# A change to a kernel

A Trainium2 kernel in raw Bass. Each change is traced through the code before it is run; then its result is given, and at the end why.

## The inputs

From the reference program:

~~~python
D_MODEL = 1024
BATCH = 1
SEQ = 512
DEPTH = 1
CHUNK = 64
EPS = 1e-6
D_MIX = D_MODEL
ATT_HEADS = 8
ATT_KV_HEADS = 2
ATT_HEAD_DIM = 64
ATT_REP = ATT_HEADS // ATT_KV_HEADS
WINDOW = 128
WIN_CHUNKS = WINDOW // CHUNK
ATT_WIDTH = ATT_HEADS * ATT_HEAD_DIM
KV_WIDTH = ATT_KV_HEADS * ATT_HEAD_DIM
SGU_WIDTH = D_MIX - ATT_WIDTH
SGU_GROUPS = 4
SGU_GROUP_DIM = SGU_WIDTH // SGU_GROUPS
SGU_LEN = 128
IN_WIDTH = ATT_WIDTH + 2 * KV_WIDTH + 2 * SGU_WIDTH
PEER_HEADS = 8
N_KEYS = 128
N_EXPERTS = N_KEYS * N_KEYS
PEER_TOPK = 16
D_KEY = 256
D_HALF = D_KEY // 2
PEER_TOKEN_BLOCK = 128
kernel_name = "hybrid_swa_sink_gmlp_peer_block"
_drawn_inputs = setup_inputs
def setup_inputs(seed: int = 0) -> dict:
    key = jax.random.key(seed)
    ks = jax.random.split(key, 20)
    D = D_MODEL
    nrm = lambda k, shape, s: jax.random.normal(k, shape, jnp.float32) * s
    gain = lambda k: 1.0 + nrm(k, (DEPTH, D), 0.05)
    return {
        "x": nrm(ks[0], (BATCH, SEQ, D), 1.0),
        "c": nrm(ks[1], (BATCH, D), 1.0),
        "w_ada": nrm(ks[2], (DEPTH, D, 6 * D), 0.5 * D ** -0.5),
        "b_ada": nrm(ks[3], (DEPTH, 6 * D), 0.01),
        "g_pre_mix": gain(ks[4]),
        "g_post_mix": gain(ks[5]),
        "g_pre_ffn": gain(ks[6]),
        "g_post_ffn": gain(ks[7]),
        "w_in": nrm(ks[8], (DEPTH, D, IN_WIDTH), D ** -0.5),
        "attn_sinks": nrm(ks[9], (DEPTH, ATT_HEADS), 1.0),
        "sgu_norm": 1.0 + nrm(ks[10], (DEPTH, SGU_WIDTH), 0.05),
        "sgu_w": nrm(ks[11], (DEPTH, SGU_GROUPS, SGU_LEN, SGU_LEN), SGU_LEN ** -0.5),
        "sgu_b": 1.0 + nrm(ks[12], (DEPTH, SGU_GROUPS, SGU_LEN), 0.1),
        "w_out": nrm(ks[13], (DEPTH, D_MIX, D), D_MIX ** -0.5),
        "peer_query": nrm(ks[14], (DEPTH, D, PEER_HEADS * D_KEY), D ** -0.5),
        "peer_keys": nrm(ks[15], (DEPTH, PEER_HEADS, 2, N_KEYS, D_HALF), D_HALF ** -0.5),
        "peer_down": nrm(ks[16], (DEPTH, N_EXPERTS, D), D ** -0.5),
        "peer_up": nrm(ks[17], (DEPTH, N_EXPERTS, D), D ** -0.5),
    }
def setup_inputs(seed=0):
    import zlib
    import numpy as np
    out = dict(_drawn_inputs(seed))
    spreads = {}
    factors = {'g_post_ffn': 4.136, 'attn_sinks': 4.288}
    for name, (base, spread) in spreads.items():
        noise = np.random.default_rng([zlib.crc32(name.encode()), seed]).standard_normal(out[name].shape)
        drawn = base * np.exp(spread * noise) if base else spread * noise
        out[name] = __import__('jax').numpy.asarray(drawn.astype(out[name].dtype))
    for name, factor in factors.items():
        out[name] = (out[name] * factor).astype(out[name].dtype)
    return out
~~~

## The kernel

This version passes the check below. Parts that the changes do not touch are left out, as marked.

~~~python
from contextlib import ExitStack
import concourse.bass as bass
from concourse import mybir
F32 = mybir.dt.float32
F32R = mybir.dt.float32r
U32 = mybir.dt.uint32
ALU = mybir.AluOpType
ACT = mybir.ActivationFunctionType
AXX = mybir.AxisListType.X
P = 128
D = 1024
T = 512
KT = D // P
NB = T // P
HEADS, KV_HEADS, HD = 8, 2, 64
CHUNK = 64
ATT = HEADS * HD
KVW = KV_HEADS * HD
SGU = D - ATT
GROUPS = SGU // P
IN_W = ATT + 2 * KVW + 2 * SGU
K_AT, V_AT = ATT, ATT + KVW
U_AT, SV_AT = ATT + 2 * KVW, ATT + 2 * KVW + SGU
PH = 8
TOPK = 16
KEYS = 128
TILES = KEYS
EPS = 1e-6
LOWEST = -3.0e38
ADA_COLUMN_A = [2, 3, 0, 1]
ADA_ROW_1 = [4, 5]
# ... lines 32 to 42 stand in the diff
BY_POOL, BY_ACT = 2, 2
GB = NB - 1
TD = GB * P
PICKS = PH * TOPK
ROWS_16, ROWS_4 = 3, 8
AT_4 = ROWS_16 * TOPK
AT_1 = AT_4 + (ROWS_4 - ROWS_16) * 4
# ... lines 50 to 64 left out
def rounds_plan():
    steps, late = [], 0
    for r in range(ROUNDS):
        a = EARLY + 2 * r
        quota = EARLY * (r + 1) // (ROUNDS + 1) - late
        for half in range(2):
            steps.append(("D", a + half))
            for _ in range((quota + 1 - half) // 2):
# ... lines 73 to 84 left out
ROWS_KEPT, ROWS_HEADS, ROWS_ROUNDS = 4, 3, 2
# ... lines 86 to 117 left out
class Chain:
    def __init__(self, eng, sem):
        self.eng, self.sem, self.base, self.n = eng, sem, 0, 0
    def mark(self, ins):
        ins.then_inc(self.sem, 1)
        self.n += 1
    def wait(self, but=0):
        self.eng.wait_ge(self.sem, self.base + self.n - but)
    def link(self, ins):
        self.mark(ins)
        self.wait()
class Region:
    def __init__(self, nc, start, limit):
        self.nc, self.at, self.limit = nc, start, limit
    def __call__(self, name, shape, dt=F32):
        size = 4
        for n in shape:
            size *= n
        t = self.nc.alloc_sbuf_tensor_at(name, [P] + list(shape), dt, offset=self.at)
        self.at += -(-size // 32) * 32
# ... lines 138 to 144 stand in the diff
            return ctx.enter_context(nc.semaphore(name))
        base, limit = -(-nc.sbuf_base // 32) * 32, nc.sbuf_usable_end
        kept = Region(nc, base, limit)
        ident = kept("ident", [P])
        iota = kept("iota", [P])
        ones = kept("ones", [P])
        columns = kept("columns", [VECS])
        modc_at = kept.at
        modc = kept("modc", [48])
        scale1 = kept("scale1", [KT])
        scale2 = kept("scale2", [KT])
        ssq = kept("ssq", [32])
        root = kept("root", [32])
        svsum = kept("svsum", [NB])
        x1 = kept("x1", [NB, D])
        gg2 = kept("gg2", [D])
        h2nat_at = kept.at
        h2nat = kept("h2nat", [D])
# ... lines 163 to 175 left out
        xn1 = Region(nc, catT_at, rest_at)("xn1", [NB, D])
        r = Region(nc, rest_at, limit)
        gg1 = r("gg1", [D])
        hT_at = r.at
        HTW = CHUNK + T
        hT = r("hT", [KT, HTW])
        w_in_at = r.at
        w_in_sb = r("w_in_sb", [KT, IN_W])
        ada_at = r.at
        ada = [r(f"ada{i}", [KT, 512]) for i in range(ADA_SLOTS)]
# ... lines 186 to 190 left out
        c_col = r("c_col", [KT])
        part = [r("part0", [2, 512])]
# ... lines 193 to 200 left out
        part += [r("part1", [2, 512])]
# ... lines 202 to 209 left out
        w_out_sb = r("w_out_sb", [KT, D])
# ... lines 211 to 217 left out
        gp1 = r("gp1", [D])
        gp2 = r("gp2", [D])
        xn2 = r("xn2", [NB, D])
# ... lines 221 to 231 left out
        rows_heads = [r(f"rows{i}", [D]) for i in range(ROWS_KEPT, ROWS_KEPT + ROWS_HEADS)]
# ... lines 233 to 261 left out
        rows = [r(f"rows{i}", [D]) for i in range(ROWS_KEPT)] + rows_heads
# ... lines 263 to 266 left out
        up = [r(f"up{i}", [D]) for i in range(1, SLOTS)]
        y = r("y", [D])
        r = Region(nc, hot_at, stage_at)
        uhi = [r("uhi0", [D], F32R)]
        ulo = [r("ulo0", [D], F32R)]
# ... lines 272 to 275 left out
        uhi += [r(f"uhi{i}", [D], F32R) for i in range(1, SLOTS)]
        ulo += [r(f"ulo{i}", [D], F32R) for i in range(1, SLOTS)]
        up = [r("up0", [D])] + up
# ... lines 279 to 282 left out
        rows += [r(f"rows{i}", [D]) for i in range(ROWS_KEPT + ROWS_HEADS, ROWS)]
        yn = [r(f"yn{i}", [D]) for i in range(2)]
        junk = r("junk", [D])
        bank = [ctx.enter_context(nc.psum_tensor(f"bank{i}", [P, 512], F32)) for i in range(8)]
# ... lines 287 to 290 left out
        ada_v = w_ada[0].rearrange("(k p) n -> p k n", p=P)
        w_in_v = w_in[0].rearrange("(k p) n -> p k n", p=P)
        w_out_v = w_out[0].rearrange("(k p) n -> p k n", p=P)
        wq_v = peer_query[0].rearrange("(k p) n -> p k n", p=P)
        down_v = down_t
        up_v = peer_up[0].rearrange("(n p) d -> n p d", p=P)
        def row(ap):
            return ap.broadcast_to([P] + list(ap.shape[1:]))
        def one(view, n):
            return view[bass.ds(n, 1)].rearrange("o p m -> (o p) m")
# ... lines 301 to 309 stand in the diff
        down_in = [sem(f"down_in{i}") for i in range(DOWNS)]
        gel_out = [sem(f"gel_out{i}") for i in range(2)]
        up_in = [sem(f"up_in{i}") for i in range(SLOTS)]
        gate_in = [[sem(f"gate_in{g}_{i}") for i in range(2)] for g in range(2)]
        gel_in = [sem(f"gel_in{i}") for i in range(SLOTS)]
        row_in = [sem(f"row_in{i}") for i in range(ROWS)]
        stored_part = [sem(f"stored_part{i}") for i in range(2)]
        out_done = sem("out_done")
        ident_ok, zeros_ok = sem("ident_ok"), sem("zeros_ok")
        pe_rows, pe_wT, pe_ada, pe_h1, pe_z = (sem(n) for n in ("pe_rows", "pe_wT", "pe_ada", "pe_h1", "pe_z"))
        pe_s, pe_pt, pe_o, pe_sgu, pe_mix = (sem(n) for n in ("pe_s", "pe_pt", "pe_o", "pe_sgu", "pe_mix"))
# ... lines 321 to 326 stand in the diff
        act_h2, act_wq, act_q, act_sc, act_gexp, act_pick, act_g = (
            sem(n) for n in ("act_h2", "act_wq", "act_q", "act_sc", "act_gexp", "act_pick", "act_g"))
        act_far, act_hit = sem("act_far"), sem("act_hit")
        act_away, act_hot = sem("act_away"), sem("act_hot")
        act_dhi, act_gelu, act_hn, act_g3 = (sem(n) for n in ("act_dhi", "act_gelu", "act_hn", "act_g3"))
# ... lines 332 to 339 stand in the diff
            sem(n) for n in ("dve_mix", "dve_x1", "dve_xn2", "dve_htmp", "dve_h2"))
        dve_half, dve_top, dve_pair, dve_sel, dve_bsub, dve_pick, dve_hot = (
            sem(n) for n in ("dve_half", "dve_top", "dve_pair", "dve_sel", "dve_bsub", "dve_pick", "dve_hot"))
        dve_dlo = sem("dve_dlo")
        dve_act, dve_alo, dve_ulo = sem("dve_act"), sem("dve_alo"), sem("dve_ulo")
        dve_ids, dve_row, dve_coef, dve_out = (sem(n) for n in ("dve_ids", "dve_row", "dve_coef", "dve_out"))
        pool_wq, pool_off, pool_hit, pool_hot, pool_own, pool_idx, pool = (
            sem(n) for n in ("pool_wq", "pool_off", "pool_hit", "pool_hot", "pool_own", "pool_idx", "pool"))
        block = ctx.enter_context(nc.Block())
        @block.sync
        def _(sp):
            sp.dma_start(vecs[ROW_C:ROW_C + KT, :], c.rearrange("o (k p) -> (o k) p", p=P)).then_inc(rows_in, 16)
            sp.dma_start(vecs[ROW_B:ROW_B + 48, :], b_ada.rearrange("o (k p) -> (o k) p", p=P)).then_inc(rows_in, 16)
            sp.dma_start(vecs[ROW_G1:ROW_G1 + KT, :], g_pre_mix.rearrange("o (k p) -> (o k) p", p=P)).then_inc(rows_in, 16)
            sp.dma_start(vecs[ROW_G2:ROW_G2 + KT, :], g_pre_ffn.rearrange("o (k p) -> (o k) p", p=P)).then_inc(rows_in, 16)
# ... lines 355 to 379 stand in the diff
            load_ada(7)
# ... lines 381 to 387 stand in the diff
            sp.dma_start(gp1[:], row(g_post_mix)).then_inc(gp_in, 16)
            sp.dma_start(gp2[:], row(g_post_ffn)).then_inc(gp_in, 16)
            sp.dma_start(keysT[:], keys_t).then_inc(keys_in, 16)
            def load_wq(h, s):
                sp.dma_start(wq[s][:], wq_v[:, :, bass.ds(h * 256 + s * P, P)]).then_inc(wq_in[s], 16)
            def load_down(n):
# ... lines 394 to 464 left out
            for kind, n in PLAN:
                if kind == "D":
# ... lines 467 to 481 left out
            for n, b in enumerate((GB, 0, 1, 2)):
                sp.wait_ge(dve_out, n + 1)
                sp.dma_start(out_v[b], x1[:, b, :]).then_inc(out_done, 16)
            sp.wait_ge(out_done, 16 * NB)
        @block.gpsimd
        def _(gp):
            gp.memset(ident[:], 0.0).then_inc(pool, 1)
            gp.memset(ones[:], 1.0).then_inc(ident_ok, 1)
# ... lines 490 to 492 left out
            gp.affine_select(out=ident[:], in_=ident[:], compare_op=ALU.not_equal, fill=1.0, base=0,
                             pattern=[[-1, P]], channel_multiplier=1).then_inc(ident_ok, 1)
            gp.wait_ge(ident_ok, 3)
            gp.memset(hT[:, :, 0:CHUNK], 0.0).then_inc(zeros_ok, 1)
            gp.wait_ge(zeros_ok, 1)
            gp.memset(kT[:, 0:CHUNK], 0.0).then_inc(zeros_ok, 1)
            gp.wait_ge(zeros_ok, 2)
            gp.memset(wT[CHUNK:P, :, 0:CHUNK], 0.0).then_inc(zeros_ok, 1)
# ... lines 501 to 513 left out
            def weigh_hits(h, s):
                gp.wait_ge(act_hit, 2 * h + s + 1)
                gp.wait_ge(dve_top, h + 1)
                gp.tensor_tensor(hit[s][:], hit[s][:],
                                 topf[h % 2][:, s].unsqueeze(2).broadcast_to([P, NB, TOPK, TOPK]),
                                 ALU.mult).then_inc(pool_hit, 1)
            def gather(n):
# ... lines 521 to 524 left out
                table = peer_down if n < PICKS else peer_up
                at = bass.IndirectOffsetOnAxis(ap=ids[:, n % PICKS:n % PICKS + 1], axis=0)
                gp.indirect_dma_start(rows[row_slot(n)][:], None, table[0], at).then_inc(row_in[row_slot(n)], 16)
# ... lines 528 to 558 left out
            def hot_rows(m, u):
# ... lines 560 to 562 left out
                ch.link(gp.tensor_copy(own[u][:], pickT[:, :, m * TB + TB - BY_POOL:m * TB + TB]))
                gp.nop(nofuse=True)
                for k in range(BY_POOL):
                    gp.tensor_scalar(gated1[u][:, TB - BY_POOL + k, :], iota[:], own[u][:, 0, k:k + 1], own[u][:, 2, k:k + 1],
                                     ALU.is_equal, ALU.mult).then_inc(pool_hot, 1)
# ... lines 568 to 580 left out
        @block.scalar
        def _(act):
            act.dma_start(sgw[:], sgu_w[0].rearrange("g i j -> i g j")).then_inc(sgw_in, 16)
            act.wait_ge(rows_in, 64)
            act.activation(vecs[0:KT, :], vecs[0:KT, :], ACT.Silu).then_inc(act_silu, 1)
            for b in range(NB):
                act.wait_ge(x_in[b], 16)
# ... lines 588 to 598 stand in the diff
                    act.wait_ge(pe_pt, 2 * b - 2)
                for s in range(2):
                    act.wait_ge(pe_s, 2 * b + s + 1)
                    act.activation(s_sb[b % 2][:, 4 * s:4 * s + 4, :].rearrange("p h k -> p (h k)"),
                                   bank[1 + s][:], ACT.Copy).then_inc(act_s, 1)
            def exps(b):
                act.wait_ge(dve_sub, 2 * b + 2)
# ... lines 606 to 619 left out
            for m in range(Z_JOBS):
                act.wait_ge(pe_z, m + 1)
                got = bank[Z_BANKS[m]]
                if m == Z_K:
                    act.activation(kT[:, CHUNK:], got[:], ACT.Copy).then_inc(act_z, 1)
                elif m < Z_V:
                    act.activation(qT[:, m - Z_Q, :], got[:], ACT.Copy, scale=HD ** -0.5).then_inc(act_z, 1)
                elif m < Z_SV:
                    dst = v if m == Z_V else vs
                    act.activation(dst[:].rearrange("p b n -> p (b n)"), got[:], ACT.Copy).then_inc(act_z, 1)
                elif m < Z_U:
                    act.activation(sv[:, m - Z_SV, :], got[:], ACT.Gelu, accum_out=svsum[:, m - Z_SV:m - Z_SV + 1]).then_inc(act_z, 1)
# ... lines 632 to 638 stand in the diff
                    scores_out(1)
                elif m == Z_SV + 2:
                    transposed_out(0)
                    exps(1)
                elif m == Z_SV + 3:
                    attended_out(0)
                    scores_out(2)
# ... lines 646 to 657 left out
                elif m == Z_U + 2:
                    transposed_out(2)
                    act.wait_ge(dve_ms, 2)
                    act.activation(root[:, 4:8], ssq[:, 4:8], ACT.Sqrt).then_inc(act_root, 1)
# ... lines 662 to 672 left out
            for b in range(NB):
# ... lines 674 to 677 left out
                act.wait_ge(dve_ms, 3 + 2 * b)
                act.activation(root[:, 8 + b:9 + b], ssq[:, 16 + b:17 + b], ACT.Sqrt).then_inc(act_root, 1)
                act.wait_ge(dve_x1, b + 1)
                act.activation(xn2[:, b, :], x1[:, b, :], ACT.Square, accum_out=ssq[:, 20 + b:21 + b]).then_inc(act_ss, 1)
                act.wait_ge(dve_ms, 4 + 2 * b)
                act.activation(root[:, 12 + b:13 + b], ssq[:, 20 + b:21 + b], ACT.Sqrt).then_inc(act_root, 1)
# ... lines 684 to 717 left out
            def hits(h):
                for s in range(2):
# ... lines 720 to 723 left out
                    act.activation(flat, flat, ACT.Relu, bias=ones[:, 0:1], scale=-1.0).then_inc(act_hit, 1)
# ... lines 725 to 762 left out
            def hot_rows(m, u):
                for k in range(TB - BY_ACT, TB):
                    act.activation(onehot2[u][:, k, :], iota[:], ACT.Abs, bias=pickT[:, 1, m * TB + k:m * TB + k + 1],
                                   scale=-1.0).then_inc(act_away, 1)
                act.wait_ge(act_away, BY_ACT * (m + 1))
                own = onehot2[u][:, TB - BY_ACT:, :]
                act.activation(own, own, ACT.Relu, bias=ones[:, 0:1], scale=-1.0).then_inc(act_hot, 1)
# ... lines 770 to 824 left out
            for k, (kind, n) in enumerate(PLAN):
                if kind == "D":
# ... lines 827 to 837 left out
            act.wait_ge(dve_ms, 2 + 2 * NB + 1)
            act.activation(root[:, 19:20], ssq[:, 27:28], ACT.Sqrt).then_inc(act_root, 1)
            for b in range(GB):
# ... lines 841 to 845 left out
                act.wait_ge(dve_ms, 2 + 2 * NB + 2 + b)
                act.activation(root[:, 16 + b:17 + b], ssq[:, 24 + b:25 + b], ACT.Sqrt).then_inc(act_root, 1)
        @block.vector
        def _(ve):
            ch = Chain(ve, dve)
            def mean_square(dst, src, width):
                return ve.tensor_scalar(dst, src, 1.0 / width, EPS, ALU.mult, ALU.add)
            ve.wait_ge(pe_rows, 1)
# ... lines 854 to 874 stand in the diff
            ch.link(ve.tensor_copy(wT[0:CHUNK, :, :], got[0:CHUNK]))
            ve.tensor_copy(wT[CHUNK:P, :, CHUNK:P], got[CHUNK:P, :, CHUNK:P]).then_inc(dve_wT, 1)
            multiply_ada(0)
# ... lines 878 to 886 stand in the diff
            def make_scale(dst, first, row_g):
                return ve.scalar_tensor_tensor(out=dst[:], in0=modc[:, first:first + KT], scalar=1.0,
# ... lines 889 to 903 stand in the diff
                half = gg[:, s * 512:s * 512 + 512]
                ve.tensor_tensor(half, bank[7][:], half, ALU.add).then_inc(dve_gg, 1)
            def softmax_front(b):
                s = s_sb[b % 2]
                sink = asink[b % 2]
                ve.wait_ge(act_s, 2 * b + 2)
                if b == 0:
                    ch.link(ve.memset(s[0:CHUNK, :, 0:CHUNK], LOWEST))
                ch.link(ve.tensor_reduce(out=amax[:], in_=s[:], axis=AXX, op=ALU.max))
                ch.link(ve.tensor_tensor(amax[:], amax[:], sinks[:], ALU.max))
# ... lines 914 to 916 left out
            def softmax_back(b):
                s = s_sb[b % 2]
                ve.wait_ge(act_exp, 2 * b + 2)
                ch.link(ve.tensor_reduce(out=asum[:], in_=s[:], axis=AXX, op=ALU.add))
                ch.link(ve.tensor_tensor(asum[:], asum[:], asink[b % 2][:], ALU.add))
                ch.link(ve.reciprocal(asum[:], asum[:]))
                ve.tensor_tensor(s[:], s[:], asum[:].unsqueeze(2).broadcast_to([P, HEADS, P]), ALU.mult).then_inc(dve_p, 1)
            def spatial(g):
                ve.wait_ge(pe_sgu, g + 1)
                dst = catT[:, 4 + g, :]
                ch.link(ve.tensor_tensor(dst.rearrange("p (b i) -> p b i", b=NB),
                                         bank[5 + g % 2][:].rearrange("p (b i) -> p b i", b=NB),
                                         sgub[:, g].unsqueeze(1).broadcast_to([P, NB, P]), ALU.add))
                ve.tensor_tensor(dst, dst, uT[:, g, :], ALU.mult).then_inc(dve_sgu, 1)
# ... lines 931 to 946 left out
            ve.wait_ge(act_z, Z_U)
            ch.link(ve.tensor_scalar(svsum[:], svsum[:], -1.0 / SGU, None, ALU.mult))
            for b in range(NB):
                ve.tensor_scalar(sv[:, b, :], sv[:, b, :], svsum[:, b:b + 1], None, ALU.add).then_inc(dve_center, 1)
# ... lines 951 to 954 left out
            mean_square(ssq[:, 4:8], ssq[:, 4:8], SGU).then_inc(dve_ms, 1)
            ve.wait_ge(act_root, 2)
            ch.link(ve.reciprocal(root[:, 4:8], root[:, 4:8]))
            for b in range(NB):
                ve.scalar_tensor_tensor(out=sv[:, b, :], in0=sv[:, b, :], scalar=root[:, 4 + b:5 + b], in1=sgun[:],
                                        op0=ALU.mult, op1=ALU.mult).then_inc(dve_vn, 1)
# ... lines 961 to 965 left out
            for gg, gp in ((gg1, gp1), (gg2, gp2)):
                ch.mark(ve.tensor_tensor(gg[:], gg[:], gp[:], ALU.mult))
            for b in range(NB):
                ve.wait_ge(act_ss, NB + 3 * b + 2)
                ch.link(ve.tensor_tensor(ssq[:, 16 + b:17 + b], ssq[:, 8 + 2 * b:9 + 2 * b], ssq[:, 9 + 2 * b:10 + 2 * b], ALU.add))
                mean_square(ssq[:, 16 + b:17 + b], ssq[:, 16 + b:17 + b], D).then_inc(dve_ms, 1)
                ve.wait_ge(act_root, 3 + 2 * b)
                ch.link(ve.reciprocal(root[:, 8 + b:9 + b], root[:, 8 + b:9 + b]))
                for s in range(2):
                    half = slice(s * 512, s * 512 + 512)
                    ve.scalar_tensor_tensor(out=xn2[:, b, half], in0=bank[1 + 2 * (b % 2) + s][:],
                                            scalar=root[:, 8 + b:9 + b], in1=gg1[:, half],
                                            op0=ALU.mult, op1=ALU.mult).then_inc(dve_mix, 1)
                ve.wait_ge(dve_mix, 2 * b + 2)
                ve.tensor_tensor(x1[:, b, :], x1[:, b, :], xn2[:, b, :], ALU.add).then_inc(dve_x1, 1)
                ve.wait_ge(act_ss, NB + 3 * b + 3)
                mean_square(ssq[:, 20 + b:21 + b], ssq[:, 20 + b:21 + b], D).then_inc(dve_ms, 1)
                ve.wait_ge(act_root, 4 + 2 * b)
                ch.link(ve.reciprocal(root[:, 12 + b:13 + b], root[:, 12 + b:13 + b]))
                ve.tensor_scalar(xn2[:, b, :], x1[:, b, :], root[:, 12 + b:13 + b], None, ALU.mult).then_inc(dve_xn2, 1)
            add_bias(SC2)
            add_bias(SH2)
            ch.wait()
            ch.link(make_scale(scale2, SC2, ROW_G2))
            for j in range(KT + 1):
                if j < KT:
# ... lines 992 to 995 left out
                    ve.tensor_scalar(htmp[j % 2][:], bank[3 + j % 4][:], scale2[:, j:j + 1],
                                     modc[:, SH2 + j:SH2 + j + 1], ALU.mult, ALU.add).then_inc(dve_htmp, 1)
# ... lines 998 to 1001 left out
            def stand_alone():
                ve.nop(nofuse=True)
            def after_the_list(b):
                if b % 2 == 0:
                    ch.wait(but=2)
                    stand_alone()
            def top16(values, found, places, between):
                for half in range(2):
                    k = slice(8 * half, 8 * half + 8)
                    for b in range(NB):
# ... lines 1012 to 1015 left out
                        ch.mark(ve.max(found(b)[:, k], values(b)))
                    for b in range(NB):
                        after_the_list(b)
                        ch.mark(ve.max_index(places(b)[:, k], found(b)[:, k], values(b)))
                    if half == 0:
                        for b in range(NB):
                            after_the_list(b)
                            ch.mark(ve.match_replace(out=values(b), in_to_replace=found(b)[:, k], in_values=values(b),
# ... lines 1024 to 1035 left out
            def row_op(n):
                k = row_slot(n)
                ve.wait_ge(row_in[k], 16 * row_use(n))
                if n < PICKS:
                    ve.scalar_tensor_tensor(out=rows[k][:], in0=rows[k][:], scalar=1.0, in1=h2nat[:], op0=ALU.mult,
                                            op1=ALU.mult, accum_out=dots[:, n:n + 1]).then_inc(dve_row, 1)
                elif n == PICKS:
                    ve.wait_ge(act_g3, 1)
                    ve.tensor_tensor(coef[:], gel3[:], gate3[:], ALU.mult).then_inc(dve_coef, 1)
                    ve.wait_ge(dve_coef, 1)
                    ve.tensor_scalar(y[:], rows[k][:], coef[:, 0:1], None, ALU.mult).then_inc(dve_row, 1)
                else:
                    ve.wait_ge(dve_row, n)
                    ve.scalar_tensor_tensor(out=y[:], in0=rows[k][:], scalar=coef[:, n - PICKS:n - PICKS + 1], in1=y[:],
                                            op0=ALU.mult, op1=ALU.add).then_inc(dve_row, 1)
            def select(h):
                ve.wait_ge(pool_hit, 2 * h + 2)
                for s in range(2):
                    ve.tensor_reduce(out=pick[:, s, :, h, :],
                                     in_=hit[s][:], axis=AXX, op=ALU.add).then_inc(dve_sel, 1)
            def expert_numbers(h):
# ... lines 1057 to 1059 left out
                ch.link(ve.scalar_tensor_tensor(out=number[:], in0=pick[:, 0, GB, h, :], scalar=float(KEYS),
                                                in1=pick[:, 1, GB, h, :], op0=ALU.mult, op1=ALU.add))
                ve.tensor_copy(ids[:, h * TOPK:(h + 1) * TOPK], number[:]).then_inc(dve_ids, 1)
            def sums(h, between):
                ch.wait()
                for at, a, a_end, wide in ((0, 0, ROWS_16, TOPK), (AT_4, ROWS_16, ROWS_4, 4), (AT_1, ROWS_4, TOPK, 1)):
                    tall = a_end - a
                    last = ve.tensor_tensor(
                        cand[:, :, at:at + tall * wide].rearrange("p b (i j) -> p b i j", i=tall),
                        top[:, 0, :, a:a_end].unsqueeze(3).broadcast_to([P, NB, tall, wide]),
                        top[:, 1, :, 0:wide].unsqueeze(2).broadcast_to([P, NB, tall, wide]), ALU.add)
                    if a_end < TOPK:
                        ch.mark(last)
                last.then_inc(dve_half, 1)
                ch.wait()
                ve.wait_ge(dve_half, h + 1)
                top16(lambda b: cand[:, b], lambda b: bests[:, b, :], lambda b: besti[:, b, :], between)
            def picks_of(h):
                ve.tensor_copy(topf[h % 2][:], topi[:]).then_inc(dve_top, 1)
                ch.wait()
                ch.mark(ve.tensor_copy(best[:, :, h, :], bests[:]))
                ch.mark(ve.tensor_single_scalar(pair[:, 0], besti[:], 4, op=ALU.logical_shift_right))
                ch.mark(ve.tensor_single_scalar(pair[:, 1], besti[:], 2, op=ALU.logical_shift_right))
                ch.mark(ve.tensor_copy(place[:], besti[:]))
                ch.wait()
                ch.link(ve.tensor_copy(pairf[h % 2][:], pair[:]))
                a, b = pairf[h % 2][:, 0], pairf[h % 2][:, 1]
                ch.link(ve.scalar_tensor_tensor(out=a, in0=b, scalar=float(ROWS_16 - AT_4 // 4), in1=a,
                                                op0=ALU.add, op1=ALU.max))
                ch.link(ve.scalar_tensor_tensor(out=a, in0=place[:], scalar=float(ROWS_4 - AT_1), in1=a,
                                                op0=ALU.add, op1=ALU.max))
                ch.link(ve.tensor_scalar(start[:], a, 4.0, float(AT_4 - 4 * ROWS_16), ALU.mult, ALU.add))
                ch.link(ve.scalar_tensor_tensor(out=start[:], in0=a, scalar=float(TOPK), in1=start[:],
                                                op0=ALU.mult, op1=ALU.min))
                ch.link(ve.scalar_tensor_tensor(out=start[:], in0=a, scalar=float(AT_1 - ROWS_4), in1=start[:],
                                                op0=ALU.add, op1=ALU.min))
                ve.tensor_tensor(b, place[:], start[:], ALU.subtract).then_inc(dve_pair, 1)
            for _ in range(IN_FRONT):
# ... lines 1098 to 1129 left out
            ch.link(ve.tensor_reduce(out=bsum[:], in_=best[:], axis=AXX, op=ALU.add))
            ch.link(ve.reciprocal(bsum[:], bsum[:]))
            ve.tensor_tensor(pick[:, 2], best[:], bsum[:].unsqueeze(3).broadcast_to([P, NB, PH, TOPK]),
                             ALU.mult).then_inc(dve_pick, 1)
# ... lines 1134 to 1139 left out
            ch.mark(ve.tensor_copy(gate3[:], pick[:, 2, GB].rearrange("p h k -> p (h k)")))
            expert_numbers(PH - 1)
            ve.wait_ge(act_pick, 3)
            def hot_rows(m, u):
# ... lines 1144 to 1147 left out
                for k in range(TB - BY_POOL):
                    ve.tensor_scalar(gated1[u][:, k, :], iota[:], pickT[:, 0, m * TB + k:m * TB + k + 1],
                                     pickT[:, 2, m * TB + k:m * TB + k + 1], ALU.is_equal, ALU.mult).then_inc(dve_hot, 1)
# ... lines 1151 to 1164 left out
            def activations(u):
# ... lines 1166 to 1175 left out
                ve.tensor_tensor(gelu[j][:].rearrange("p (w t) -> p w t", w=CHUNKS),
                                 got[:].rearrange("p (w t) -> p w t", w=CHUNKS),
                                 gate[g][k % 2][:, :, UPS[u] % GSET, :], ALU.mult).then_inc(dve_act, 1)
# ... lines 1179 to 1193 left out
            for k, (kind, n) in enumerate(PLAN):
# ... lines 1195 to 1199 left out
                if kind == "D" and n + 2 < TILES:
# ... lines 1201 to 1205 left out
            def residual(b, normed):
                ve.tensor_tensor(x1[:, b, :], x1[:, b, :], normed[:], ALU.add).then_inc(dve_out, 1)
            ve.wait_ge(act_ss, NB + 3 * NB + 1)
            mean_square(ssq[:, 27:28], ssq[:, 27:28], D).then_inc(dve_ms, 1)
            ve.wait_ge(act_root, 2 + 2 * NB + 1)
            ch.link(ve.reciprocal(root[:, 19:20], root[:, 19:20]))
            ch.link(ve.scalar_tensor_tensor(out=yn[0][:], in0=y[:], scalar=root[:, 19:20], in1=gg2[:],
                                            op0=ALU.mult, op1=ALU.mult))
            residual(GB, yn[0])
            for b in range(GB):
                ve.wait_ge(act_ss, NB + 3 * NB + 2 * b + 3)
                ch.link(ve.tensor_tensor(ssq[:, 24 + b:25 + b], ssq[:, 24 + b:25 + b], ssq[:, 28 + b:29 + b], ALU.add))
                mean_square(ssq[:, 24 + b:25 + b], ssq[:, 24 + b:25 + b], D).then_inc(dve_ms, 1)
                ve.wait_ge(act_root, 2 + 2 * NB + 2 + b)
                ch.link(ve.reciprocal(root[:, 16 + b:17 + b], root[:, 16 + b:17 + b]))
                if b:
                    ve.wait_ge(dve_out, b)
                for s in range(2):
                    half = slice(s * 512, s * 512 + 512)
                    ch.mark(ve.scalar_tensor_tensor(out=yn[(b + 1) % 2][:, half], in0=bank[1 + 2 * b + s][:],
                                                    scalar=root[:, 16 + b:17 + b], in1=gg2[:, half],
                                                    op0=ALU.mult, op1=ALU.mult))
                ch.wait()
                residual(b, yn[(b + 1) % 2])
        @block.tensor
        def _(pe):
            pe.wait_ge(act_silu, 1)
            pe.wait_ge(ident_ok, 3)
            pe.transpose(bank[7][:, 0:VECS], vecs[0:VECS, :], ident[0:VECS, 0:VECS]).then_inc(pe_rows, 1)
            pe.wait_ge(sgw_in, 16)
            for g in range(GROUPS):
# ... lines 1237 to 1268 stand in the diff
                for s in range(2):
                    side = slice(s * HD, (s + 1) * HD)
                    for j in range(4):
                        for q in range(2):
                            at = b * P + q * CHUNK
                            last = pe.matmul(bank[1 + s][q * CHUNK:(q + 1) * CHUNK, j * P:(j + 1) * P],
                                             qT[side, j, at:at + CHUNK], kT[side, at:at + P], start=True, stop=True)
                    last.then_inc(pe_s, 1)
            def transpose_probs(b):
# ... lines 1278 to 1280 left out
                for s in range(2):
                    for j in range(4):
                        last = pe.transpose(bank[3 + s][:, j * P:(j + 1) * P], s_sb[b % 2][:, 4 * s + j, :], ident[:])
                    last.then_inc(pe_pt, 1)
            def attend(b):
                pe.wait_ge(act_pt, 2 * b + 2)
                for h in range(HEADS):
                    for q in range(2):
                        last = pe.matmul(bank[3][(h % 2) * HD:(h % 2 + 1) * HD, (h // 2) * P + q * CHUNK:(h // 2) * P + (q + 1) * CHUNK],
                                         (v if q else vs)[:, b, (h // 4) * HD:(h // 4 + 1) * HD],
                                         pT[b % 2][:, h, q * CHUNK:(q + 1) * CHUNK], start=True, stop=True)
                last.then_inc(pe_o, 1)
            def mix_positions(g):
                pe.wait_ge(dve_vn, NB)
                if g >= 2:
                    pe.wait_ge(dve_sgu, g - 1)
                for b in range(NB):
# ... lines 1298 to 1307 stand in the diff
                elif m == Z_U:
                    pe.wait_ge(w_u_in, 16)
                if Z_SV <= m < Z_U:
                    at = CHUNK + (m - Z_SV) * P
                    for k in range(KT):
                        last = pe.matmul(got[:], hT[:, k, at:at + P], w_in_sb[:, k, SV_AT:SV_AT + SGU],
                                         start=k == 0, stop=k == KT - 1)
                elif m < Z_V or m >= Z_U:
                    for k in range(KT):
                        if m >= Z_U:
                            w = w_in_sb[:, k, U_AT + (m - Z_U) * P:U_AT + (m - Z_U + 1) * P]
                        elif m == Z_K:
# ... lines 1320 to 1325 stand in the diff
                    for b in range(NB):
                        for k in range(KT):
                            last = pe.matmul(got[:, b * P:(b + 1) * P], hT[:, k, at + b * P:at + (b + 1) * P],
                                             w_in_sb[:, k, V_AT:V_AT + KVW], start=k == 0, stop=k == KT - 1)
                last.then_inc(pe_z, 1)
                if m in Z_ADA:
                    ada_chunk(Z_ADA[m])
                if m == Z_SV:
                    pe.wait_ge(act_z, Z_SV)
                    scores(0)
                elif m == Z_SV + 1:
                    scores(1)
                elif m == Z_SV + 2:
                    transpose_probs(0)
                elif m == Z_SV + 3:
# ... lines 1341 to 1351 left out
            pe.wait_ge(act_z, Z_JOBS)
# ... lines 1353 to 1375 left out
            for j in range(KT + 2):
                if j < KT:
                    if j >= 4:
                        pe.wait_ge(dve_htmp, j - 3)
                    for b in range(NB):
                        last = pe.transpose(bank[3 + j % 4][:, b * P:(b + 1) * P], xn2[:, b, j * P:(j + 1) * P], ident[:])
                    last.then_inc(pe_h2, 1)
                if 1 <= j <= KT:
                    k = j - 1
                    pe.wait_ge(dve_htmp, k + 1)
                    pe.transpose(bank[7 * (k // 4)][:, (k % 4) * P:(k % 4 + 1) * P], htmp[k % 2][:, GB * P:T],
                                 ident[:]).then_inc(pe_hn, 1)
# ... lines 1388 to 1443 left out
            for k in range(3):
                for b in range(GB):
                    last = pe.transpose(bank[4 + k][:, b * P:(b + 1) * P], pick[:, k, b].rearrange("p h k -> p (h k)"), ident[:])
# ... lines 1447 to 1493 left out
            for kind, n in PLAN:
                if kind == "D":
# ... lines 1496 to 1500 left out
_INS = ["x", "c", "w_ada", "b_ada", "g_pre_mix", "g_post_mix", "g_pre_ffn", "g_post_ffn", "w_in", "attn_sinks",
        "sgu_norm", "sgu_w", "sgu_b", "w_out", "peer_query", "peer_keys", "peer_down", "peer_up"]
def kernel(**inputs):
    import numpy as np
    import concourse.bacc as bacc
    from concourse.bass_utils import run_bass_kernel_spmd
    nc = bacc.Bacc("TRN2", target_bir_lowering=False, num_devices=1)
    arrays = {f"in_{n}": np.ascontiguousarray(inputs[n]) for n in _INS}
    arrays["in_down_t"] = np.ascontiguousarray(
# ... lines 1510 to 1515 stand in the diff
    ran = run_bass_kernel_spmd(nc, [arrays], core_ids=[0])
    return ran.results[0]["out_x"]
~~~

## The check

Each version is built for the chip and then run in the instruction-level simulator with its race detector on. The run must end, and the outputs must be finite and agree with the reference within bounds. A version can fail by a data race, a semaphore race, a deadlock, NaN or inf, wrong values, a read of memory that it has not written, or a refusal by the build. The simulator fills memory that was never written with NaN and refuses most reads of bytes that still belong to an earlier tile.

## Change 1, to the kernel above

~~~diff
--- before.py
+++ after.py
@@ -32,11 +32,12 @@
 ADA_COLUMN_B = [8, 9, 6, 7]
 ADA_ROW_2 = [10, 11]
 ADA_ORDER = ADA_COLUMN_A + ADA_ROW_1 + ADA_COLUMN_B + ADA_ROW_2
-ADA_SLOTS = 3
+ADA_SLOTS, ADA_PIECES = 3, 4
 SH1, SC1, SH2, SC2 = 0, 8, 24, 32
 ROW_C, ROW_B, ROW_G1, ROW_G2, VECS = 0, 8, 56, 64, 72
 Z_K, Z_Q, Z_V, Z_VS, Z_SV, Z_U, Z_JOBS = 0, 1, 5, 6, 7, 11, 15
-Z_BANKS = [5, 6, 1, 2, 3] + [5, 6] * 5
+Z_BANKS = [6, 5, 1, 2, 3] + [5, 6] * 5
+H1_BANKS = [5, 6, 1, 2, 3, 4, 7, 5]
 Z_ADA = {2: 4, 3: 5, 4: 6, 5: 7, 6: 8, 7: 9, 9: 10, 10: 11}
 HEAD_STEPS = 3 * 20 + 12
 TB = 8
@@ -138,7 +139,7 @@
         assert self.at <= self.limit, (name, self.at - self.limit)
         return t
 def build_block(nc, x, c, w_ada, b_ada, g_pre_mix, g_post_mix, g_pre_ffn, g_post_ffn, w_in, attn_sinks,
-                sgu_norm, sgu_w, sgu_b, w_out, peer_query, peer_keys, peer_down, peer_up, down_t, keys_t, out):
+                sgu_norm, sgu_w, sgu_b, w_out, peer_query, peer_keys, peer_down, peer_up, down_t, keys_t, w_q, out):
     ctx = ExitStack()
     with ctx:
         def sem(name):
@@ -301,9 +302,9 @@
         def one_down(n):
             return down_v[bass.ds(n, 1)].rearrange("o p k e -> (o p) k e")
         rows_in, sgw_in, misc_in, w_out_in = sem("rows_in"), sem("sgw_in"), sem("misc_in"), sem("w_out_in")
-        w_qkv_in, w_sv_in, w_u_in = sem("w_qkv_in"), sem("w_sv_in"), sem("w_u_in")
+        w_kv_in, w_q_in, w_sv_in, w_u_in = sem("w_kv_in"), sem("w_q_in"), sem("w_sv_in"), sem("w_u_in")
         x_in = [sem(f"x_in{i}") for i in range(NB)]
-        ada_in = [sem(f"ada_in{i}") for i in range(ADA_SLOTS)]
+        ada_in = [[sem(f"ada_in{i}_{q}") for q in range(ADA_PIECES)] for i in range(ADA_SLOTS)]
         gp_in, keys_in = sem("gp_in"), sem("keys_in")
         wq_in = [sem(f"wq_in{i}") for i in range(2)]
         stored = [sem(f"stored{i}") for i in range(2)]
@@ -321,6 +322,7 @@
         pe_h2, pe_q, pe_sc, pe_pick = (sem(n) for n in ("pe_h2", "pe_q", "pe_sc", "pe_pick"))
         pe_g, pe_d, pe_y, pe_hn = (sem(n) for n in ("pe_g", "pe_d", "pe_y", "pe_hn"))
         pe_u = sem("pe_u")
+        act_xn1 = sem("act_xn1")
         act_silu, act_ss, act_root, act_h1, act_z, act_sv = (
             sem(n) for n in ("act_silu", "act_ss", "act_root", "act_h1", "act_z", "act_sv"))
         act_s, act_exp, act_pt, act_o = (sem(n) for n in ("act_s", "act_exp", "act_pt", "act_o"))
@@ -332,8 +334,8 @@
         act_ahi, act_uhi = sem("act_ahi"), sem("act_uhi")
         dve = sem("dve")
         dve_ada = sem("dve_ada")
-        dve_ms, dve_xn1, dve_mod, dve_h1, dve_wT = (
-            sem(n) for n in ("dve_ms", "dve_xn1", "dve_mod", "dve_h1", "dve_wT"))
+        dve_ms, dve_rms1, dve_mod, dve_h1, dve_wT = (
+            sem(n) for n in ("dve_ms", "dve_rms1", "dve_mod", "dve_h1", "dve_wT"))
         dve_center, dve_vn, dve_sgu, dve_sub, dve_p, dve_gg = (
             sem(n) for n in ("dve_center", "dve_vn", "dve_sgu", "dve_sub", "dve_p", "dve_gg"))
         dve_mix, dve_x1, dve_xn2, dve_htmp, dve_h2 = (
@@ -355,25 +357,24 @@
             def load_ada(n):
                 q = ADA_ORDER[n]
                 if n >= ADA_SLOTS:
-                    sp.wait_ge(dve_ada, 2 * (n - ADA_SLOTS + 1))
-                sp.dma_start(ada[n % ADA_SLOTS][:], ada_v[:, :, q * 512:q * 512 + 512]).then_inc(ada_in[n % ADA_SLOTS], 16)
+                    sp.wait_ge(dve_ada, n - ADA_SLOTS + 1)
+                rows = KT // ADA_PIECES
+                for i in range(ADA_PIECES):
+                    sp.dma_start(ada[n % ADA_SLOTS][:, i * rows:(i + 1) * rows, :],
+                                 ada_v[:, i * rows:(i + 1) * rows, q * 512:q * 512 + 512]).then_inc(ada_in[n % ADA_SLOTS][i], 16)
             load_ada(0)
             for b in range(NB):
                 sp.dma_start(x1[:, b, :], x_v[b]).then_inc(x_in[b], 16)
             for n in range(1, 4):
                 load_ada(n)
-            sp.dma_start(w_in_sb[:, :, ATT:U_AT], w_in_v[:, :, ATT:U_AT]).then_inc(w_qkv_in, 16)
-            for k in range(KT):
-                for s in range(2):
-                    sp.dma_start(w_in_sb[:, k, 0:ATT].rearrange("p (j s n) -> p j s n", j=4, s=2)[:, :, s, :],
-                                 w_in_v[:, k, s * 256:s * 256 + 256].rearrange("p (j n) -> p j n", j=4)
-                                 ).then_inc(w_qkv_in, 16)
+            sp.dma_start(w_in_sb[:, :, ATT:U_AT], w_in_v[:, :, ATT:U_AT]).then_inc(w_kv_in, 16)
+            sp.dma_start(w_in_sb[:, :, 0:ATT], w_q.rearrange("(k p) n -> p k n", p=P)).then_inc(w_q_in, 16)
+            load_ada(4)
             sp.dma_start(gg1[:], row(b_ada[:, 2 * D:3 * D])).then_inc(misc_in, 16)
             sp.dma_start(gg2[:], row(b_ada[:, 5 * D:6 * D])).then_inc(misc_in, 16)
             sp.dma_start(sgub[:].rearrange("p g i -> p (g i)"), row(sgu_b.rearrange("o g i -> o (g i)"))).then_inc(misc_in, 16)
             sp.dma_start(sgun[:], row(sgu_norm)).then_inc(misc_in, 16)
             sp.dma_start(sinks[:], row(attn_sinks)).then_inc(misc_in, 16)
-            load_ada(4)
             load_ada(5)
             sp.dma_start(w_in_sb[:, :, SV_AT:], w_in_v[:, :, SV_AT:]).then_inc(w_sv_in, 16)
             load_ada(6)
@@ -381,7 +382,7 @@
             sp.dma_start(w_in_sb[:, :, U_AT:SV_AT], w_in_v[:, :, U_AT:SV_AT]).then_inc(w_u_in, 16)
             for n in range(8, len(ADA_ORDER)):
                 load_ada(n)
-            sp.wait_ge(dve_ada, 2 * len(ADA_ORDER))
+            sp.wait_ge(dve_ada, len(ADA_ORDER))
             for q in range(2):
                 sp.dma_start(w_out_sb[:, 4 * q:4 * q + 4, :], w_out_v[:, 4 * q:4 * q + 4, :]).then_inc(w_out_in, 16)
             sp.wait_ge(pe_z, Z_JOBS)
@@ -588,11 +589,15 @@
                 act.activation(xn1[:, b, :], x1[:, b, :], ACT.Square, accum_out=ssq[:, b:b + 1]).then_inc(act_ss, 1)
             act.wait_ge(dve_ms, 1)
             act.activation(root[:, 0:NB], ssq[:, 0:NB], ACT.Sqrt).then_inc(act_root, 1)
+            act.wait_ge(dve_rms1, 1)
+            act.wait_ge(zeros_ok, 3)
+            for b in range(NB):
+                act.activation(xn1[:, b, :], x1[:, b, :], ACT.Identity, bias=hT[:, 0, 0:1],
+                               scale=root[:, b:b + 1]).then_inc(act_xn1, 1)
             act.wait_ge(dve_mod, 1)
-            act.wait_ge(zeros_ok, 3)
             for j in range(1, KT, 2):
                 act.wait_ge(pe_h1, j + 1)
-                act.activation(hT[:, j, CHUNK:], bank[1 + j % 4][:], ACT.Identity,
+                act.activation(hT[:, j, CHUNK:], bank[H1_BANKS[j]][:], ACT.Identity,
                                bias=modc[:, SH1 + j:SH1 + j + 1], scale=scale1[:, j:j + 1]).then_inc(act_h1, 1)
             def scores_out(b):
                 if b >= 2:
@@ -632,7 +637,7 @@
                 else:
                     act.activation(uT[:, m - Z_U, :], got[:], ACT.Gelu).then_inc(act_z, 1)
                 if m == Z_SV:
-                    act.wait_ge(dve_ada, 2 * 10)
+                    act.wait_ge(dve_ada, 10)
                     scores_out(0)
                 elif m == Z_SV + 1:
                     exps(0)
@@ -854,21 +859,21 @@
             ch.link(ve.tensor_copy(columns[:], bank[7][:, 0:VECS]))
             ch.link(ve.tensor_copy(c_col[:], columns[:, 0:KT]))
             def multiply_ada(n):
-                ve.wait_ge(ada_in[n % ADA_SLOTS], 16 * (n // ADA_SLOTS + 1))
                 if n >= 2:
                     ve.wait_ge(pe_ada, n - 1)
                 a, dst = ada[n % ADA_SLOTS], part[n % 2]
-                for k in range(2):
-                    ch.mark(ve.tensor_scalar(dst[:, k, :], a[:, k, :], c_col[:, k:k + 1], None, ALU.mult))
-                for k in range(2, KT):
+                for k in range(KT):
+                    if k % (KT // ADA_PIECES) == 0:
+                        ve.wait_ge(ada_in[n % ADA_SLOTS][k * ADA_PIECES // KT], 16 * (n // ADA_SLOTS + 1))
+                    if k < 2:
+                        ch.mark(ve.tensor_scalar(dst[:, k, :], a[:, k, :], c_col[:, k:k + 1], None, ALU.mult))
+                        continue
                     if k % 2 == 0:
                         ch.wait()
-                    last = ve.scalar_tensor_tensor(out=dst[:, k % 2, :], in0=a[:, k, :], scalar=c_col[:, k:k + 1],
-                                                   in1=dst[:, k % 2, :], op0=ALU.mult, op1=ALU.add)
-                    if k < KT - 2:
-                        ch.mark(last)
-                    else:
-                        last.then_inc(dve_ada, 1)
+                    ch.mark(ve.scalar_tensor_tensor(out=dst[:, k % 2, :], in0=a[:, k, :], scalar=c_col[:, k:k + 1],
+                                                    in1=dst[:, k % 2, :], op0=ALU.mult, op1=ALU.add))
+                ch.wait()
+                ve.tensor_tensor(dst[:, 0, :], dst[:, 0, :], dst[:, 1, :], ALU.add).then_inc(dve_ada, 1)
             ve.wait_ge(zeros_ok, 3)
             ve.wait_ge(pe_wT, 1)
             got = bank[6][:].rearrange("p (g i) -> p g i", g=GROUPS)
@@ -878,9 +883,7 @@
             ve.wait_ge(act_ss, NB)
             mean_square(ssq[:, 0:NB], ssq[:, 0:NB], D).then_inc(dve_ms, 1)
             ve.wait_ge(act_root, 1)
-            ch.link(ve.reciprocal(root[:, 0:NB], root[:, 0:NB]))
-            for b in range(NB):
-                ve.tensor_scalar(xn1[:, b, :], x1[:, b, :], root[:, b:b + 1], None, ALU.mult).then_inc(dve_xn1, 1)
+            ve.reciprocal(root[:, 0:NB], root[:, 0:NB]).then_inc(dve_rms1, 1)
             def add_bias(first):
                 ch.mark(ve.tensor_tensor(modc[:, first:first + KT], bank[0][:, first:first + KT],
                                          columns[:, ROW_B + first:ROW_B + first + KT], ALU.add))
@@ -889,15 +892,18 @@
                                                in1=columns[:, row_g:row_g + KT], op0=ALU.add, op1=ALU.mult)
             for n in range(1, 4):
                 multiply_ada(n)
+                if n == 2:
+                    ve.wait_ge(pe_ada, 2)
+                    add_bias(SC1)
+                    ch.wait()
+                    ch.mark(make_scale(scale1, SC1, ROW_G1))
             ve.wait_ge(pe_ada, 4)
-            add_bias(SC1)
             add_bias(SH1)
             ch.wait()
-            make_scale(scale1, SC1, ROW_G1).then_inc(dve_mod, 1)
-            ve.wait_ge(dve_mod, 1)
+            ve.nop(nofuse=True).then_inc(dve_mod, 1)
             for j in range(0, KT, 2):
                 ve.wait_ge(pe_h1, j + 1)
-                ve.tensor_scalar(hT[:, j, CHUNK:], bank[1 + j % 4][:], scale1[:, j:j + 1],
+                ve.tensor_scalar(hT[:, j, CHUNK:], bank[H1_BANKS[j]][:], scale1[:, j:j + 1],
                                  modc[:, SH1 + j:SH1 + j + 1], ALU.mult, ALU.add).then_inc(dve_h1, 1)
             def gate_half(n, gg, s):
                 ve.wait_ge(pe_ada, n + 1)
@@ -1237,32 +1243,30 @@
                 last = pe.transpose(bank[6][:, g * P:(g + 1) * P], sgw[:, g, :], ident[:])
             last.then_inc(pe_wT, 1)
             def ada_chunk(n):
-                pe.wait_ge(dve_ada, 2 * n + 2)
+                pe.wait_ge(dve_ada, n + 1)
                 if n in (4, 5, 10, 11):
                     if n != 4:
                         pe.wait_ge(dve_gg, {5: 1, 10: 2, 11: 3}[n])
-                    for e in range(2):
-                        last = pe.matmul(bank[7][:], ones[:], part[n % 2][:, e, :], start=e == 0, stop=e == 1)
+                    last = pe.matmul(bank[7][:], ones[:], part[n % 2][:, 0, :], start=True, stop=True)
                 else:
                     for j in range(4):
                         col = 4 * ADA_ORDER[n] + j
-                        for e in range(2):
-                            last = pe.matmul(bank[0][:, col:col + 1], part[n % 2][:, e, j * P:(j + 1) * P],
-                                             ones[:, 0:1], start=e == 0, stop=e == 1)
+                        last = pe.matmul(bank[0][:, col:col + 1], part[n % 2][:, 0, j * P:(j + 1) * P],
+                                         ones[:, 0:1], start=True, stop=True)
                 last.then_inc(pe_ada, 1)
-            for n in range(4):
+            def transpose_x(j):
+                for b in range(NB):
+                    last = pe.transpose(bank[H1_BANKS[j]][:, b * P:(b + 1) * P], xn1[:, b, j * P:(j + 1) * P], ident[:])
+                last.then_inc(pe_h1, 1)
+            ada_chunk(0)
+            pe.wait_ge(act_xn1, NB)
+            pe.wait_ge(dve_wT, 1)
+            for j in range(KT - 1):
+                transpose_x(j)
+            for n in range(1, 4):
                 ada_chunk(n)
-            for j in range(KT):
-                if j == 0:
-                    pe.wait_ge(dve_xn1, NB)
-                if j >= 4:
-                    pe.wait_ge(act_h1 if j % 2 else dve_h1, (j - 4) // 2 + 1)
-                for b in range(NB):
-                    last = pe.transpose(bank[1 + j % 4][:, b * P:(b + 1) * P], xn1[:, b, j * P:(j + 1) * P], ident[:])
-                last.then_inc(pe_h1, 1)
-            pe.wait_ge(act_h1, 4)
-            pe.wait_ge(dve_h1, 4)
-            pe.wait_ge(dve_wT, 1)
+            pe.wait_ge(dve_h1, 1)
+            transpose_x(KT - 1)
             def scores(b):
                 if b >= 1:
                     pe.wait_ge(act_s, 2 * b)
@@ -1298,10 +1302,13 @@
                     last = pe.matmul(bank[5 + g % 2][:, b * P:(b + 1) * P], sv[:, b, g * P:(g + 1) * P], wT[:, g, :],
                                      start=True, stop=True)
                 last.then_inc(pe_sgu, 1)
-            pe.wait_ge(w_qkv_in, 16 * (1 + 2 * KT))
+            pe.wait_ge(w_kv_in, 16)
+            pe.wait_ge(act_h1, 1)
             for m in range(Z_JOBS):
                 if m >= 5:
-                    pe.wait_ge(act_z, m - 4 if m < Z_SV else m - 1)
+                    pe.wait_ge(act_z, max(m - 4, 2) if m < Z_SV else m - 1)
+                if m == Z_Q:
+                    pe.wait_ge(w_q_in, 16)
                 got = bank[Z_BANKS[m]]
                 if m == Z_SV:
                     pe.wait_ge(w_sv_in, 16)
@@ -1320,6 +1327,8 @@
                             w = w_in_sb[:, k, K_AT:K_AT + KVW]
                         else:
                             w = w_in_sb[:, k, (m - Z_Q) * P:(m - Z_Q + 1) * P]
+                        if m == Z_K:
+                            pe.wait_ge(act_h1 if k % 2 else dve_h1, k // 2 + 1)
                         last = pe.matmul(got[:], w, hT[:, k, CHUNK:], start=k == 0, stop=k == KT - 1)
                 else:
                     at = CHUNK if m == Z_V else 0
@@ -1510,6 +1519,8 @@
         inputs["peer_down"][0].reshape(TILES, P, KT, P).transpose(0, 3, 2, 1))
     arrays["in_keys_t"] = np.ascontiguousarray(
         inputs["peer_keys"][0].reshape(2 * PH, KEYS, P).transpose(2, 0, 1))
+    arrays["in_w_q"] = np.ascontiguousarray(
+        inputs["w_in"][0][:, :ATT].reshape(D, 2, 4, HD).transpose(0, 2, 1, 3).reshape(D, ATT))
     args = [nc.dram_tensor(n, a.shape, mybir.dt.from_np(a.dtype), kind="ExternalInput").ap() for n, a in arrays.items()]
     result = nc.dram_tensor("out_x", arrays["in_x"].shape, F32, kind="ExternalOutput").ap()
     build_block(nc, *args, result)
~~~

### Trace

1. Hunks in order.
- Constants: `ADA_PIECES = 4`; `Z_BANKS` starts `[6, 5, 1, 2, 3]`; `H1_BANKS = [5, 6, 1, 2, 3, 4, 7, 5]`.
- `build_block` gains `w_q`; `in_w_q` is appended on the host.
- `w_qkv_in` splits into `w_kv_in` and `w_q_in`; `ada_in` becomes 3 x 4; `act_xn1` is new; `dve_xn1` becomes `dve_rms1`.
- SP: `load_ada` issues four pieces, its `dve_ada` thresholds halve, and `load_ada(4)` moves earlier.
- ACT: `xn1` is now written by Identity with bias `hT[:, 0, 0:1]`; odd h1 columns use `H1_BANKS`; one threshold becomes 10.
- DVE: `multiply_ada` waits per piece and folds its two halves; `add_bias(SC1)` moves into the loop at `n == 2`; a `nop` signals `dve_mod`.
- PE: one matmul per ada output; `transpose_x(0..6)` sits between chunks 0 and 1, and column 7 follows chunk 3; the Z loop waits per k.

2. Host weights. `reshape(D, 2, 4, HD).transpose(0, 2, 1, 3)` gives the order j, s, n. That is the layout `"p (j s n) -> p j s n"` that the removed DMAs built. The dict order is ..., down_t, keys_t, w_q, which matches the parameters before `out`. `w_q_in` is waited for at `m == Z_Q`, and `w_kv_in` before the loop covers the K and V columns.

3. Ada slots. Piece i covers rows 2i and 2i+1. At k = 0, 2, 4, 6 the wait index `k * 4 // 8` is 0, 1, 2, 3. For n = 0 the value is 16; for n = 3, slot 0, it is 32. Can load 3 overwrite slot 0 while it is read? It waits for `dve_ada >= 1`. That increment sits on a `tensor_tensor` after `ch.wait()`, which covers all eight marked reads. Load 11 waits for 9, meaning multiply 8 has finished. Each piece semaphore therefore has one DMA in flight.

4. Arithmetic in `multiply_ada`. k = 0 and 1 write the halves; k = 2 waits for both before accumulating, as do 4 and 6. The fold waits for 6 and 7. Reuse of `part[n % 2]` at n = 2 waits for `pe_ada >= 1`, so chunk 0 has read its operand. Chunk n waits for `dve_ada >= n + 1`, one increment per multiply. SP's final wait of 12 and ACT's wait of 10 agree with that count.

5. Building `xn1` on ACT. Is the bias written first? `zeros_ok >= 3` includes the memset of `hT[:, :, 0:CHUNK]`, and h1 writes only columns from `CHUNK` on. The scale is `root[:, b:b+1]` after `dve_rms1`. The earlier Square output in `xn1` completed before `dve_ms`, through `act_ss`. PE waits for `act_xn1 >= 4`. The operands are legal [P, 1] values.

6. Banks of the early transposes. Bank 7 held the transposed rows, copied out by a linked DVE instruction before `dve_wT`; bank 6 held `sgw`, whose copies end at `dve_wT`. PE waits for `dve_wT` before j = 0. Columns 0..6 take 5, 6, 1, 2, 3, 4, 7, all distinct. Column 7 returns to bank 5 after `dve_h1 >= 1`, when column 0 has been read.

7. Z banks. m = 0 writes bank 6 after `act_h1 >= 1`, so column 1 was read. Within m = 0, k = 6 requires `dve_h1 >= 4` and k = 7 requires `act_h1 >= 4`, so all h1 banks are free before m = 1 uses bank 5. m = 5 reuses bank 5 from m = 1 and waits for `max(1, 2)` = 2, which is right. m = 6 reuses bank 6 with 2 where 1 suffices. m = 7 waits for 6, covering m = 5. Chunk 4 writes bank 7 at m = 2, after column 6 was read.

8. Could the early-phase order deadlock? PE: chunk 0 needs multiply 0; `act_xn1` needs the RMS steps that DVE does before multiply 1; transposes 0..6 need nothing later; chunks 1..3 need multiplies 1..3. DVE multiply 2 needs chunk 0, and multiply 3 needs chunk 1. `load_ada(4)` on SP needs only multiply 1. No cycle appears in the printed lines.

9. `ve.nop(nofuse=True).then_inc(dve_mod, 1)`. The Trainium skill's PSUM page warns that a trailing nop is not a completion signal. Here `ch.wait()` stands in front, and both `add_bias` and `make_scale` were marked, so the data is complete before the nop.

10. The moved `add_bias(SC1)`. Values first: `ADA_ORDER` starts 2, 3, so chunks 0 and 1 write bank 0 columns 8..15, exactly `SC1`; `pe_ada >= 2` covers them. Which PE work may run during that read? DVE order at n = 2: the fold of multiply 2 increments `dve_ada` to 3, then `ve.wait_ge(pe_ada, 2)`, then `add_bias(SC1)` reads `bank[0][:, 8:16]`. PE after chunk 1 runs `ada_chunk(2)`, whose only wait is `pe.wait_ge(dve_ada, 3)`, already granted by the fold. Chunk 2 has q = 0 and writes `bank[0][:, col:col + 1]` for columns 0..3 on all partitions.

11. Does anything order the two? DVE waits for 2, not 3, so chunk 2 need not be finished; chunk 2 waits for 3, issued before the read. Chunk 3 is held by multiply 4's count, after the read's `ch.wait()`, but chunk 2 is not. If chunk 1 ended earlier, the fold releases both at the same moment; if it ends later, chunk 1's increment releases DVE while PE goes straight into chunk 2. The columns are disjoint, but the Trainium skill's PSUM page says two engines on one bank and quadrant collide even at disjoint columns, with a TensorE write against a VectorE read named. The removed order read only after `pe_ada >= 4`, when no A chunk remained.

12. Neighbours of that spot. `add_bias(SH1)` waits for `pe_ada >= 4`. The next bank 0 writes are chunks 6 and up at m = 4, behind h1 waits that follow `dve_mod`, so that read is ordered.

13. Weighing. Layouts, counts, slot reuse and the transposes' banks close. The remaining fault is bank 0: PE's chunk 2 write against DVE's `SC1` read, unordered on every schedule and likely to overlap in time. The values themselves would be right, so the forecast is a conflict reported by the race check. The doubt is whether that check works per bank or only per byte.

Verdict before the run: it fails with a data race (chance of passing: 27 in 100).

### Result

The version failed with a data race.

~~~text
PsumBankConflict: PSUM bank conflict (core 0): PE WRITE(bank0) and the earlier DVE READ(bank0) both use PSUM bank 0, partitions 0-31, and nothing orders them: the earlier instruction is DVE instruction #34 and engine PE is only synchronized with DVE instructions through #33.
Prior Instruction I-5306 : DVE TensorTensor wait:S[pe_ada]>=2 out=[dt.float32@modc_53_set+8:[[48, 128], [1, 8]]] in=[dt.float32@bank0_set+8:[[512, 128], [1, 8]], dt.float32@columns_52_set+16:[[72, 128], [1, 8]]] op=AluOpType.add  update:S[dve]++1
Current Instruction I-9210 :  PE Matmult wait:S[dve_ada]>=3 out=[dt.float32@bank0_set:[[512, 128], [1, 1]]] in=[dt.float32@ones_51_set:[[128, 128], [1, 1]], dt.float32@part0_82_set:[[1024, 128], [1, 128]]] start_tensor_calc=True stop_tensor_calc=True tile_size=(128, 128) tile_position=(0, 0) 
~~~

## Trying a fix

Steps 10 and 11 found it: DVE #34, the `add_bias(SC1)` read waiting for `pe_ada` 2, meets PE's chunk 2 write, released at `dve_ada` 3. PE is synchronized only through #33. The read must wait for chunk 2 as well; chunk 3 is already held.

~~~diff
--- before.py
+++ after.py
@@ -894,5 +894,5 @@
                 multiply_ada(n)
                 if n == 2:
-                    ve.wait_ge(pe_ada, 2)
+                    ve.wait_ge(pe_ada, 3)
                     add_bias(SC1)
                     ch.wait()
~~~

At `pe_ada >= 3` chunk 2 has left bank 0, and chunk 3 needs `dve_ada >= 4`, whose fold follows the read's `ch.wait()`. Both sides are ordered. Chunk 2 needs only multiply 2 and PE work that never waits for `dve_mod`, so no cycle arises. The early `scale1` is kept. The remaining risk is a second fault, hidden until now, in the new bank order or in a left-out line. Chance of passing: 85 in 100.

The patched version passed the check.

The run agrees that both sides of the `SC1` read are now ordered: the wait for 3 puts chunk 2 before it, and the `ch.wait()` in front of the fourth `dve_ada` increment already put chunk 3 after it. The patched version was not run on a chip. The patch cures the fault with one changed count. It gives up the overlap of that read with chunk 2, also holds `multiply_ada(3)`, which DVE issues after the read, until chunk 2 is done, and keeps `make_scale` ahead of that multiply. The pass is for the version as a whole, and the printed lines show no second place to mend.

## Why change 1 failed

The deciding rule, on the Trainium skill's PSUM page, goes by bank and 32-partition quadrant, so columns 8 to 15 and columns 0 to 3 of `bank[0]` still conflict. Before the change, `add_bias(SC1)` stood behind `ve.wait_ge(pe_ada, 4)`, after chunks 0 to 3.

A chip is exposed too: by that page a TensorE write overlapping a VectorE read on one bank and quadrant raises `PSUM_COLLISION` and mostly corrupts the read. Whether the two overlap in time here is not run.

The trace in hindsight. The forecast was right. Steps 10 and 11 decided it, naming the very pair in the message.

Step 11 has one false detail: "Chunk 3 is held by multiply 4's count". Chunk 3 waits for `dve_ada >= 4`, and the fourth increment comes from `multiply_ada(3)`. Its conclusion stands, since that multiply follows the read's `ch.wait()`, and the repair rests on it.

The result settles the doubt in step 13: the check works by bank, not by byte. The patched version keeps the split weights, the piece semaphores, `H1_BANKS` and the per-k waits, so steps 2 to 7 agree with its pass. It keeps step 9's `nop` as well, and the check accepts it behind `ch.wait()`.

To carry over. When a PSUM read is moved ahead of later matmuls into the same bank and 32-partition quadrant, check that every matmul there either has finished before the read or waits for the read's completion, directly or through an increment ordered after it, and not only for an increment the reading engine issued earlier; disjoint columns do not help.
